# Redistribution of the expert weight loads between the sync and scalar DMA queues in the MoE phase

A Trainium2 kernel in raw Bass, reviewed for correctness before it was run.

## The reference

~~~python
import jax, jax.numpy as jnp
from jax import lax
import numpy as np
D_MODEL = 1024
BATCH = 1
SEQ = 512
DEPTH = 1
DEC_BATCH = 8
DEC_SEQ = 4
PAST_LEN = 512
PAGE_SIZE = 128
HEAD_DIM = 64
ATTN_PATTERNS = ((128, 1), (512, 4), (2048, 16))
N_ATTN_GROUPS = len(ATTN_PATTERNS)
HEADS_PER_GROUP = 4
N_HEADS = N_ATTN_GROUPS * HEADS_PER_GROUP
ATTN_WIDTH = N_HEADS * HEAD_DIM
ATTN_MIX_WIDTH = HEADS_PER_GROUP * HEAD_DIM
ROT_DIM = HEAD_DIM // 4
ROPE_THETA = 500000.0
CONV_CH = D_MODEL // 2
CONV_WIDTH = 31
N_BRANCHES = 2
IN_WIDTH = 3 * ATTN_WIDTH + 2 * CONV_CH + N_BRANCHES * D_MODEL
N_EXPERT_GROUPS = 4
EXPERTS_PER_GROUP = 8
N_EXPERTS = N_EXPERT_GROUPS * EXPERTS_PER_GROUP
TOP_K = 2
D_EXPERT = D_MODEL // 2
MOE_BLOCK = 128
DN_ALPHA = (2 * DEPTH) ** 0.25
DN_BETA = (8 * DEPTH) ** -0.25
LN_EPS = 1e-5
SCALE = HEAD_DIM ** -0.5
NEG_INF = -1e30
kernel_name = "dilated_conv_hier_moe_decoder_step"
def layer_norm(x, g, b):
    xf = x.astype(jnp.float32)
    mu = jnp.mean(xf, -1, keepdims=True)
    var = jnp.mean(jnp.square(xf - mu), -1, keepdims=True)
    return ((xf - mu) * lax.rsqrt(var + LN_EPS) * g.astype(jnp.float32) + b.astype(jnp.float32)).astype(x.dtype)
def partial_rotary(x, pos):
    half = ROT_DIM // 2
    inv_freq = ROPE_THETA ** (-jnp.arange(half, dtype=jnp.float32) / half)
    ang = pos.astype(jnp.float32)[:, None] * inv_freq[None, :]
    cos, sin = jnp.cos(ang)[:, None, :], jnp.sin(ang)[:, None, :]
    xr = x[..., :ROT_DIM].astype(jnp.float32)
    x1, x2 = xr[..., :half], xr[..., half:]
    rot = jnp.concatenate([x1 * cos - x2 * sin, x2 * cos + x1 * sin], -1).astype(x.dtype)
    return jnp.concatenate([rot, x[..., ROT_DIM:]], -1)
def project_inputs(x, w_in, b_in, pos):
    z = x @ w_in + b_in
    sizes = [ATTN_WIDTH] * 3 + [CONV_CH, CONV_CH, N_BRANCHES * D_MODEL]
    q, k, v, ua, ub, gate_logits = jnp.split(z, np.cumsum(sizes)[:-1].tolist(), axis=-1)
    hs = x.shape[:-1] + (N_HEADS, HEAD_DIM)
    q = partial_rotary(q.reshape(hs), pos)
    k = partial_rotary(k.reshape(hs), pos)
    u = ua * jax.nn.sigmoid(ub)
    return q, k, v.reshape(hs), u, gate_logits
def masked_softmax_stats(s):
    m = jnp.max(s, -1, keepdims=True)
    p = jnp.exp(s - m)
    l = jnp.sum(p, -1, keepdims=True)
    return p / l, (m + jnp.log(l))[..., 0]
def dilated_group_prompt(q, k, v, dil, steps):
    B, S, H, E = q.shape
    L = S // dil
    nb = -(-L // steps)
    Lp = nb * steps
    def to_blocks(t):
        t = t.reshape(B, L, dil, H, E).transpose(0, 2, 1, 3, 4)
        t = jnp.pad(t, ((0, 0), (0, 0), (0, Lp - L), (0, 0), (0, 0)))
        return t.reshape(B, dil, nb, steps, H, E)
    qb, kb, vb = to_blocks(q), to_blocks(k), to_blocks(v)
    def with_prev(t):
        prev = jnp.pad(t[:, :, :-1], ((0, 0), (0, 0), (1, 0), (0, 0), (0, 0), (0, 0)))
        return jnp.concatenate([prev, t], axis=3)
    kw, vw = with_prev(kb), with_prev(vb)
    s = jnp.einsum('bdnqhe,bdnkhe->bdnhqk', qb, kw, preferred_element_type=jnp.float32) * SCALE
    qi = jnp.arange(steps)[:, None]
    kj = jnp.arange(2 * steps)[None, :]
    band = (kj >= qi) & (kj <= qi + steps)
    has_prev = (jnp.arange(nb) > 0)[:, None, None] | (kj >= steps)[None]
    mask = (band[None] & has_prev)[:, None]
    p, lse = masked_softmax_stats(jnp.where(mask, s, NEG_INF))
    o = jnp.einsum('bdnhqk,bdnkhe->bdnqhe', p, vw.astype(jnp.float32))
    o = o.reshape(B, dil, Lp, H, E)[:, :, :L].transpose(0, 2, 1, 3, 4).reshape(B, S, H, E)
    lse = jnp.swapaxes(lse, -1, -2).reshape(B, dil, Lp, H)[:, :, :L].transpose(0, 2, 1, 3).reshape(B, S, H)
    return o, lse
def dilated_group_sample(q, k, v, cache_kv, window, dil):
    steps = window // dil
    T = q.shape[1]
    Wb = cache_kv.shape[1]
    full = jnp.concatenate([cache_kv, jnp.stack([k, v], axis=2).astype(cache_kv.dtype)], axis=1)
    idx = Wb + jnp.arange(T)[:, None] - dil * jnp.arange(steps + 1)[None, :]
    valid = idx >= 0
    sel = full[:, jnp.maximum(idx, 0)]
    s = jnp.einsum('bthe,btkhe->bthk', q, sel[:, :, :, 0], preferred_element_type=jnp.float32) * SCALE
    p, lse = masked_softmax_stats(jnp.where(valid[:, None, :], s, NEG_INF))
    o = jnp.einsum('bthk,btkhe->bthe', p, sel[:, :, :, 1].astype(jnp.float32))
    keep = min(window, Wb + T)
    return o, lse, full[:, -keep:]
def combine_groups(outs, lses):
    o = jnp.stack(outs, axis=-3)
    lse = jnp.stack(lses, axis=-2)
    w = jax.nn.softmax(lse, axis=-2)
    mixed = jnp.sum(o * w[..., None], axis=-3)
    return mixed.reshape(mixed.shape[:-2] + (ATTN_MIX_WIDTH,))
def causal_depthwise(u_ext, w_dw, b_dw):
    out = lax.conv_general_dilated(u_ext, w_dw[:, None, :].astype(u_ext.dtype), (1,), 'VALID',
                                   dimension_numbers=('NWC', 'WIO', 'NWC'), feature_group_count=CONV_CH)
    return out + b_dw
def mix_prompt(x, w_in, b_in, w_dw, b_dw):
    S = x.shape[1]
    q, k, v, u, gate_logits = project_inputs(x, w_in, b_in, jnp.arange(S))
    outs, lses, kv_states = [], [], []
    for g, (window, dil) in enumerate(ATTN_PATTERNS):
        hs = slice(g * HEADS_PER_GROUP, (g + 1) * HEADS_PER_GROUP)
        o, lse = dilated_group_prompt(q[:, :, hs], k[:, :, hs], v[:, :, hs], dil, window // dil)
        outs.append(o)
        lses.append(lse)
        kv_states.append(jnp.stack([k[:, :, hs], v[:, :, hs]], axis=2)[:, -min(window, S):])
    attn = combine_groups(outs, lses).astype(x.dtype)
    conv = causal_depthwise(jnp.pad(u, ((0, 0), (CONV_WIDTH - 1, 0), (0, 0))), w_dw, b_dw)
    return attn, conv, gate_logits, kv_states, u[:, -(CONV_WIDTH - 1):]
def mix_sample(x, kv_caches, conv_state, w_in, b_in, w_dw, b_dw):
    T = x.shape[1]
    q, k, v, u, gate_logits = project_inputs(x, w_in, b_in, PAST_LEN + jnp.arange(T))
    outs, lses, kv_states = [], [], []
    for g, (window, dil) in enumerate(ATTN_PATTERNS):
        hs = slice(g * HEADS_PER_GROUP, (g + 1) * HEADS_PER_GROUP)
        o, lse, kv_new = dilated_group_sample(q[:, :, hs], k[:, :, hs], v[:, :, hs], kv_caches[g], window, dil)
        outs.append(o)
        lses.append(lse)
        kv_states.append(kv_new)
    attn = combine_groups(outs, lses).astype(x.dtype)
    u_ext = jnp.concatenate([conv_state.astype(u.dtype), u], axis=1)
    conv = causal_depthwise(u_ext, w_dw, b_dw)
    return attn, conv, gate_logits, kv_states, u_ext[:, -(CONV_WIDTH - 1):]
def hierarchical_moe(h, w_rg, b_rg, w_re, b_re, w_eg, w_eu, w_ed):
    xt = h.reshape(-1, D_MODEL)
    N = xt.shape[0]
    xf = xt.astype(jnp.float32)
    g_logits = xf @ w_rg.astype(jnp.float32) + b_rg.astype(jnp.float32)
    g_sel = jnp.argmax(g_logits, axis=-1)
    p_g = jnp.take_along_axis(jax.nn.softmax(g_logits, -1), g_sel[:, None], 1)
    e_logits = (xf @ w_re.astype(jnp.float32) + b_re.astype(jnp.float32)).reshape(N, N_EXPERT_GROUPS, EXPERTS_PER_GROUP)
    e_logits = jnp.take_along_axis(e_logits, g_sel[:, None, None], 1)[:, 0]
    top_v, top_i = lax.top_k(e_logits, TOP_K)
    gate = p_g * jax.nn.softmax(top_v, -1)
    expert = g_sel[:, None] * EXPERTS_PER_GROUP + top_i
    A = N * TOP_K
    e_flat = expert.reshape(A)
    order = jnp.argsort(e_flat)
    e_s = e_flat[order]
    tok_s = (jnp.arange(A) // TOP_K)[order]
    gate_s = gate.reshape(A)[order]
    counts = jnp.bincount(e_flat, length=N_EXPERTS)
    padded = ((counts + MOE_BLOCK - 1) // MOE_BLOCK) * MOE_BLOCK
    pad_end = jnp.cumsum(padded)
    pad_start = pad_end - padded
    start = jnp.cumsum(counts) - counts
    dest = pad_start[e_s] + jnp.arange(A) - start[e_s]
    n_blocks = -(-A // MOE_BLOCK) + N_EXPERTS
    rows = n_blocks * MOE_BLOCK
    buf = jnp.zeros((rows, D_MODEL), xt.dtype).at[dest].set(xt[tok_s])
    block_expert = jnp.minimum(jnp.searchsorted(pad_end, jnp.arange(n_blocks) * MOE_BLOCK, side='right'), N_EXPERTS - 1)
    def expert_block(args):
        xb, e = args
        return (jax.nn.silu(xb @ w_eg[e]) * (xb @ w_eu[e])) @ w_ed[e]
    yb = lax.map(expert_block, (buf.reshape(n_blocks, MOE_BLOCK, D_MODEL), block_expert)).reshape(rows, D_MODEL)
    y_rows = yb[dest] * gate_s[:, None].astype(yb.dtype)
    out = jnp.zeros((N, D_MODEL), yb.dtype).at[tok_s].add(y_rows)
    return out.reshape(h.shape)
def merge_and_channel_mix(x, attn, conv, gate_logits, conv_ln_g, conv_ln_b, w_conv_out, b_conv_out, w_attn_out,
                          w_o, ln1_g, ln1_b, w_rg, b_rg, w_re, b_re, w_eg, w_eu, w_ed, ln2_g, ln2_b):
    branch_c = jax.nn.silu(layer_norm(conv, conv_ln_g, conv_ln_b)) @ w_conv_out + b_conv_out
    branch_a = attn @ w_attn_out
    g_a, g_c = jnp.split(jax.nn.sigmoid(gate_logits), 2, axis=-1)
    y = (g_a * branch_a + g_c * branch_c) @ w_o
    h = layer_norm(DN_ALPHA * x + y, ln1_g, ln1_b)
    return layer_norm(DN_ALPHA * h + hierarchical_moe(h, w_rg, b_rg, w_re, b_re, w_eg, w_eu, w_ed), ln2_g, ln2_b)
def setup_inputs(seed: int = 0) -> dict:
    key = jax.random.key(seed)
    ks = jax.random.split(key, 32)
    def nrm(k, shape, scale=1.0):
        return scale * jax.random.normal(k, shape, jnp.float32)
    L = DEPTH
    wb = [min(w, PAST_LEN) for w, _ in ATTN_PATTERNS]
    kvs = (HEADS_PER_GROUP, HEAD_DIM)
    return {
        "x_prompt": nrm(ks[0], (BATCH, SEQ, D_MODEL)),
        "x_sample": nrm(ks[1], (DEC_BATCH, DEC_SEQ, D_MODEL)),
        "cache_kv_w128": nrm(ks[2], (L, DEC_BATCH, wb[0], 2) + kvs),
        "cache_kv_w512": nrm(ks[3], (L, DEC_BATCH, wb[1], 2) + kvs),
        "cache_kv_w2048": nrm(ks[4], (L, DEC_BATCH, wb[2], 2) + kvs),
        "state_conv": nrm(ks[5], (L, DEC_BATCH, CONV_WIDTH - 1, CONV_CH), 0.5),
        "w_in": nrm(ks[6], (L, D_MODEL, IN_WIDTH), D_MODEL ** -0.5),
        "b_in": nrm(ks[7], (L, IN_WIDTH), 0.01),
        "w_dw": nrm(ks[8], (L, CONV_WIDTH, CONV_CH), CONV_WIDTH ** -0.5),
        "b_dw": nrm(ks[9], (L, CONV_CH), 0.01),
        "conv_ln_g": 1.0 + nrm(ks[10], (L, CONV_CH), 0.01),
        "conv_ln_b": nrm(ks[11], (L, CONV_CH), 0.01),
        "w_conv_out": nrm(ks[12], (L, CONV_CH, D_MODEL), CONV_CH ** -0.5),
        "b_conv_out": nrm(ks[13], (L, D_MODEL), 0.01),
        "w_attn_out": nrm(ks[14], (L, ATTN_MIX_WIDTH, D_MODEL), ATTN_MIX_WIDTH ** -0.5),
        "w_o": nrm(ks[15], (L, D_MODEL, D_MODEL), DN_BETA * D_MODEL ** -0.5),
        "ln1_g": 1.0 + nrm(ks[16], (L, D_MODEL), 0.01),
        "ln1_b": nrm(ks[17], (L, D_MODEL), 0.01),
        "w_router_group": nrm(ks[18], (L, D_MODEL, N_EXPERT_GROUPS), D_MODEL ** -0.5),
        "b_router_group": nrm(ks[19], (L, N_EXPERT_GROUPS), 0.01),
        "w_router_expert": nrm(ks[20], (L, D_MODEL, N_EXPERTS), D_MODEL ** -0.5),
        "b_router_expert": nrm(ks[21], (L, N_EXPERTS), 0.01),
        "w_expert_gate": nrm(ks[22], (L, N_EXPERTS, D_MODEL, D_EXPERT), D_MODEL ** -0.5),
        "w_expert_up": nrm(ks[23], (L, N_EXPERTS, D_MODEL, D_EXPERT), D_MODEL ** -0.5),
        "w_expert_down": nrm(ks[24], (L, N_EXPERTS, D_EXPERT, D_MODEL), DN_BETA * D_EXPERT ** -0.5),
        "ln2_g": 1.0 + nrm(ks[25], (L, D_MODEL), 0.01),
        "ln2_b": nrm(ks[26], (L, D_MODEL), 0.01),
    }
def reference(x_prompt, x_sample, cache_kv_w128, cache_kv_w512, cache_kv_w2048, state_conv, w_in, b_in, w_dw,
              b_dw, conv_ln_g, conv_ln_b, w_conv_out, b_conv_out, w_attn_out, w_o, ln1_g, ln1_b, w_router_group,
              b_router_group, w_router_expert, b_router_expert, w_expert_gate, w_expert_up, w_expert_down,
              ln2_g, ln2_b):
    y_prompt, y_sample = x_prompt, x_sample
    kvp = [[], [], []]
    kvs = [[], [], []]
    convp, convs = [], []
    for l in range(DEPTH):
        tail = (conv_ln_g[l], conv_ln_b[l], w_conv_out[l], b_conv_out[l], w_attn_out[l], w_o[l], ln1_g[l], ln1_b[l],
                w_router_group[l], b_router_group[l], w_router_expert[l], b_router_expert[l], w_expert_gate[l],
                w_expert_up[l], w_expert_down[l], ln2_g[l], ln2_b[l])
        a, c, gl, kv_new, conv_new = mix_prompt(y_prompt, w_in[l], b_in[l], w_dw[l], b_dw[l])
        y_prompt = merge_and_channel_mix(y_prompt, a, c, gl, *tail)
        for g in range(N_ATTN_GROUPS):
            kvp[g].append(kv_new[g])
        convp.append(conv_new)
        caches = (cache_kv_w128[l], cache_kv_w512[l], cache_kv_w2048[l])
        a, c, gl, kv_new, conv_new = mix_sample(y_sample, caches, state_conv[l], w_in[l], b_in[l], w_dw[l], b_dw[l])
        y_sample = merge_and_channel_mix(y_sample, a, c, gl, *tail)
        for g in range(N_ATTN_GROUPS):
            kvs[g].append(kv_new[g])
        convs.append(conv_new)
    kv_w128_prompt = jnp.stack(kvp[0])
    kv_w512_prompt = jnp.stack(kvp[1])
    kv_w2048_prompt = jnp.stack(kvp[2])
    conv_prompt = jnp.stack(convp)
    kv_w128_sample = jnp.stack(kvs[0])
    kv_w512_sample = jnp.stack(kvs[1])
    kv_w2048_sample = jnp.stack(kvs[2])
    conv_sample = jnp.stack(convs)
    return (y_prompt, y_sample, kv_w128_prompt, kv_w512_prompt, kv_w2048_prompt, conv_prompt,
            kv_w128_sample, kv_w512_sample, kv_w2048_sample, conv_sample)
_drawn_inputs = setup_inputs
def setup_inputs(seed=0):
    import zlib
    import numpy as np
    out = dict(_drawn_inputs(seed))
    spreads = {}
    factors = {'b_in': 5.443,
     'b_dw': 5.793,
     'conv_ln_g': 8.0,
     'conv_ln_b': 8.0,
     'b_conv_out': 7.525,
     'ln1_g': 3.571,
     'b_router_group': 6.779,
     'b_router_expert': 8.0,
     'ln2_g': 5.565,
     'ln2_b': 5.604}
    for name, (base, spread) in spreads.items():
        noise = np.random.default_rng([zlib.crc32(name.encode()), seed]).standard_normal(out[name].shape)
        drawn = base * np.exp(spread * noise) if base else spread * noise
        out[name] = __import__('jax').numpy.asarray(drawn.astype(out[name].dtype))
    for name, factor in factors.items():
        out[name] = (out[name] * factor).astype(out[name].dtype)
    return out
~~~

## The kernel before

This version passed the check below.

Parts that the change does not touch are left out, as marked.

~~~python
from contextlib import ExitStack
import numpy as np
import concourse.bass as bass
from concourse import mybir
from concourse.alu_op_type import AluOpType as ALU
F32 = mybir.dt.float32
F32R = mybir.dt.float32r
BF16 = mybir.dt.bfloat16
I32 = mybir.dt.int32
ACT = mybir.ActivationFunctionType
AX_X = mybir.AxisListType.X
P = 128
D = 1024
KD = D // P
SEQ, NB, NT = 512, 8, 4
NS = NB * NT
N = SEQ + NS
HALF = N // 2
IN_W = 5376
MT = IN_W // P
Q0, K0, V0, UA0, UB0, G0 = 0, 6, 12, 18, 22, 26
CT = 4
CC = CT * P
TAPS = 31
PAD = TAPS - 1
HEADS, HD = 4, 64
WIN = (128, 512, 2048)
PAST = 512
ALPHA = 2 ** 0.25
EPS = 1e-5
SCALE = HD ** -0.5
NEG = -1e30
NGRP, NPER = 4, 8
NE = NGRP * NPER
FE = 512
KF = FE // P
BLK = 96
OVER = (2 * N) // BLK
NBLK = NE + OVER
LEVELS = (N - 1) // BLK
SLOTS = 3
R = 32
RB = BLK // R
GROUPS = P // R
QD, QF = D // GROUPS, FE // GROUPS
LOOP = range(3, 27)
SLOT_USES = [len(range(s, NE, 3)) for s in range(3)]
OOB = 1 << 20
TILES = [(t * P, min(P, N - t * P)) for t in range((N + P - 1) // P)]
NTT = len(TILES)
SKEYS = 3 * P + 3 * NS
PKEYS = SEQ + 2 * P
def constants():
    half = HD // 8
    order = np.arange(SEQ).reshape(P, 4).T.ravel()
    pos = np.concatenate([order, np.tile(PAST + np.arange(NT), NB)]).astype(np.float32)
# ... lines 57 to 68 left out
    rows = np.tile(np.concatenate([np.arange(BLK), np.arange(NBLK), np.arange(NE)]).astype(np.float32), (P, 1))
    p = np.arange(P)
    masks = []
    for r in range(4):
        t, key = 4 * p[:, None] + r, order[None, :]
        masks.append((key <= t) & (key >= t - WIN[0]))
    masks.append(p[None, :] <= p[:, None])
    masks.append((p[None, :] <= p[:, None]) & ((p[:, None] - p[None, :]) % 4 == 0))
    pmask = np.where(np.concatenate(masks, 1), 0.0, NEG).astype(np.float32)
    b, t = (p // 8) % NB, (p // 2) % NT
    col, new = np.arange(P)[None, :], np.arange(NS)[None, :]
    own, nt = new // NT == b[:, None], new % NT
    smask = np.concatenate([col >= t[:, None], col >= 0 * t[:, None], col % 4 == t[:, None],
                            own & (nt <= t[:, None]), own & (nt == t[:, None]), own & (nt == t[:, None])], 1)
    smask = np.where(smask, 0.0, NEG).astype(np.float32)
    token = np.zeros((P, 2, NTT), np.float32)
    for i in range(NTT):
        token[:, 0, i], token[:, 1, i] = 1 + i * P + p, i
    return np.concatenate([cos, sin, eye, rot, before, rows, token.reshape(P, -1), pmask, smask], 1)
C_COS, C_SIN = 0, N
C_EYE = 2 * N
C_ROWS = C_EYE + 3 * P
NROWS = BLK + NBLK + NE + 2 * NTT
C_PM = C_ROWS + NROWS
C_SM = C_PM + 4 * SEQ + 2 * P
C_END = C_SM + SKEYS
def build(nc, a, o):
    y_prompt, y_sample, kv0p, kv1p, kv2p, conv_p, kv0s, kv1s, kv2s, conv_s = o
    h_dram = nc.dram_tensor("h_rows", [N, D], F32, kind="Internal").ap()
    y_dram = nc.dram_tensor("expert_rows", [N, D], F32, kind="Internal").ap()
    caches = [a["cache_kv_w128"][0], a["cache_kv_w512"][0], a["cache_kv_w2048"][0]]
    const = a["constants"]
    w_pairs = a["w_in_pairs"]
    gu_d = a["gate_up_rows"].rearrange("e c p x -> (e c) p x")
    dn_d = a["down_rows"].rearrange("e p (c x) -> e c p x", c=2)
    x_p, x_s = a["x_prompt"][0].rearrange("(p r) d -> p r d", r=4), a["x_sample"].rearrange("b t d -> (b t) d")
    y_p = y_prompt[0].rearrange("(p r) d -> p r d", r=4)
    with ExitStack() as ctx:
        def sb(name, cols, dt=F32, parts=P):
            return ctx.enter_context(nc.sbuf_tensor(name, [parts, cols], dt))
        def sem(name):
            return ctx.enter_context(nc.semaphore(name))
        with nc.sbuf_tensor("region_a", [P, 12288], F32) as ea, nc.sbuf_tensor("region_b", [P, 12288], F32) as eb, nc.sbuf_tensor("z_conv_gates", [P, (MT - V0 - 6) * N], F32) as z2, \
             nc.sbuf_tensor("x_columns", [P, KD * N], F32) as xt_t, nc.sbuf_tensor("scratch", [P, 3256], F32) as sc, \
             nc.sbuf_tensor("attn_columns", [P, 2 * N], F32) as at_t:
            pass
        ea_split = sb("region_a_split", 12288, F32R)
        eb_split, z_split = sb("region_b_split", 12288, F32R), sb("z_split", (MT - V0 - 6) * N, F32R)
        xt_split, sc_split = sb("x_columns_split", KD * N, F32R), sb("scratch_split", 3256, F32R)
        at_split = sb("attn_columns_split", 2 * N, F32R)
        vt_t = sb("value_rows", 3072)
        wa_t = sb("w_attn", 2048)
        ci = sb("const_small", 3 * P + NROWS)
        colb = sb("column_vectors", 62 + TAPS * CT)
        row_gate = colb[:, 0:RB * NBLK].rearrange("p (r b) -> p r b", r=RB)
        small = sb("small", 44)
        gidx = sb("token_rows", NBLK, I32)
        over_i = sb("further_blocks", OVER + 1, I32)
        over_idx = sb("block_rows", 2 * SLOTS, I32)
        ps = ctx.enter_context(nc.psum_tensor("ps", [P, 8, 512], F32))
        eye, rot, before = ci[:, 0:P], ci[:, P:2 * P], ci[:, 2 * P:3 * P]
        iota_r = ci[:, 3 * P:3 * P + BLK]
        iota_b = ci[:, 3 * P + BLK:3 * P + BLK + NBLK]
        iota_e = ci[:, 3 * P + BLK + NBLK:3 * P + BLK + NBLK + NE]
        token = ci[:, 3 * P + BLK + NBLK + NE:].rearrange("p (k t) -> p k t", k=2)
        bdw_c, clg_c, clb_c, bco_c = (colb[:, i:i + 8] for i in (42, 46, 50, 54))
        wdw_c = colb[:, 62:62 + TAPS * CT]
        zqkv = ea[:, 0:18 * N].rearrange("p (m n) -> p m n", n=N)
# ... lines 137 to 154 left out
        SPLIT = 26 - 2
        XQ, XK = 4, KD // 4
# ... lines 157 to 165 left out
        WHOLE = 4
# ... lines 167 to 219 left out
        NK = 2 * NTT
# ... lines 221 to 230 left out
        COUNT_BANK = [3] * (NTT - 1) + [7]
        LAST_ORDER = [NTT - 1, *range(NTT - 1)]
# ... lines 233 to 247 left out
        ohr_ov = at_t[:, 0:NK * BLK].rearrange("p (i r) -> p i r", r=BLK)
        gu_place = [[eb[:, 8192:12288], ea[:, 8192:12288]], [ea[:, 0:4096], ea[:, 4096:8192]], [eb[:, 0:4096], eb[:, 4096:8192]]]
        dn_place = [z2[:, 4096:8192], z2[:, 8192:12288], z2[:, 0:4096]]
        xg = [xt_t[0:BLK, s * D:(s + 1) * D] for s in range(SLOTS)]
        yo = [vt_t[0:BLK, s * D:(s + 1) * D] for s in range(SLOTS)]
# ... lines 253 to 293 left out
        rmax, rexp, mset, cnt_ps, sel_set, idx_ps, idx_set = (
            sem(x) for x in ("rmax", "rexp", "mset", "cnt_ps", "sel_set", "idx_ps", "idx_set"))
        gu_loaded = [[sem(f"gate_up{c}_loaded{s}") for c in range(2)] for s in range(SLOTS)]
        dn_loaded = [sem(f"down_loaded{s}") for s in range(SLOTS)]
        over_chain = sem("over_chain")
        gathered = [sem(f"gathered{s}") for s in range(SLOTS)]
        scattered = [sem(f"scattered{s}") for s in range(SLOTS)]
        idx_set_e, xgt_sb, gu_ps, g_act, hid_sb, hcols_sb, dn_ps, yo_act, yo_dve = (
            sem(x) for x in ("idx_copied", "xgt_sb", "gate_up_ps", "gate_act", "hid_sb", "hcols_sb", "down_ps", "yo_act", "yo_dve"))
        ov_load = sem("ov_load")
        over_done = sem("over_done")
        fin_loaded = [sem(f"fin_loaded{t}") for t in range(NTT)]
# ... lines 306 to 309 left out
        block = ctx.enter_context(nc.Block())
        fh = [gu_place[0][0][:, t * D:(t + 1) * D] for t in range(4)] + [gu_place[0][1][:, 0:D]]
        g2row, b2row = gu_place[0][1][:, D:2 * D], gu_place[0][1][:, 2 * D:3 * D]
        U_PAIRS = [0, 2, 1, 3]
        U_TILES = [2 * pair + c for pair in U_PAIRS for c in range(2)]
# ... lines 315 to 332 left out
        STORES = 3 + 1 + NT + 3 * NT
        @block.sync
        def _(sp_e):
# ... lines 336 to 356 left out
            def copy_batch(b):
                for g, dst in enumerate((kv0s, kv1s, kv2s)):
                    w = caches[g].shape[1]
                    keep = dst.shape[2] - NT
                    src = caches[g][bass.ds(b, 1), w - keep:w].rearrange("o s two h e -> (o s two h e)").rearrange("(c f) -> c f", c=32)
                    sp_e.dma_start(dst[0, bass.ds(b, 1), 0:keep].rearrange("o s two h e -> (o s two h e)").rearrange("(c f) -> c f", c=32), src).then_inc(copied, 16)
                sp_e.dma_start(conv_s[0, bass.ds(b, 1), 0:PAD - NT].rearrange("o s c -> (o s c)").rearrange("(c f) -> c f", c=16),
                               a["state_conv"][0, bass.ds(b, 1), NT:PAD].rearrange("o s c -> (o s c)").rearrange("(c f) -> c f", c=16)).then_inc(copied, 16)
            for h in range(XQ):
                part = slice(XK * h, XK * (h + 1))
                sp_e.dma_start(wring[:, 0, part, :], w_pairs[UA0 // 2].rearrange("p (k n) -> p k n", k=KD)[:, part, :]).then_inc(x_loaded[h], 16)
                load_x(h)
            for j in range(1, 4):
                if j >= 2:
                    sp_e.wait_ge(tile_mm, 2 * (j - 1))
                load_pair(j, UA0 // 2 + U_PAIRS[j])
            with sp_e.Fori(0, 4) as i:
                for s in range(2):
                    sp_e.wait_ge(tile_mm, 4 * i + 2 * s + 6)
                    sp_e.dma_start(wring[:, s].rearrange("p k n -> p (k n)"), w_pairs[bass.ds(2 * i + s, 1)].rearrange("o p x -> p (o x)")).then_inc(win_loaded[s], 16)
                    copy_batch(2 * i + s)
            sp_e.wait_ge(tile_mm, 22)
            load_pair(12, 8)
            for g in range(8):
                if g < 2:
                    sp_e.wait_ge(tile_mm, 24 + 2 * g)
                else:
                    sp_e.wait_ge(gate_mm, 4 * (g - 1))
                load_pair(13 + g, (G0 + gate_column(2 * g)) // 2)
            store_rows()
            sp_e.wait_ge(so_sb, 1)
            sp_e.dma_start(wa, a["w_attn_out"][0].rearrange("(k p) n -> p k n", p=P)).then_inc(wa_loaded, 16)
            sp_e.wait_ge(gate_mm, 32)
            sp_e.wait_ge(stored, 16 * STORES)
            sp_e.dma_start(wco, a["w_conv_out"][0].rearrange("(k p) n -> p k n", p=P)).then_inc(wco_loaded, 16)
            sp_e.dma_start(wo, a["w_o"][0].rearrange("(k p) n -> p k n", p=P)).then_inc(wo_loaded, 16)
            def load_gates(e, s, c):
                sp_e.dma_start(gu_place[s][c], gu_d[bass.ds(2 * e + c, 1)].rearrange("o p x -> p (o x)")).then_inc(gu_loaded[s][c], 16)
            def load_down(e, s):
                sp_e.dma_start(dn_place[s][:, 0:2048], dn_d[bass.ds(e, 1), 0].rearrange("o p x -> p (o x)")).then_inc(dn_loaded[s], 16)
            load_gates(0, 0, 0)
            sp_e.wait_ge(at_sb, 4)
            for t in range(NTT):
                c0, n = TILES[t]
                if t == 0:
                    sp_e.dma_start(g1row, a["ln1_g"][0].partition_broadcast(P)).then_inc(rows1_loaded, 16)
                    sp_e.dma_start(b1row, a["ln1_b"][0].partition_broadcast(P)).then_inc(rows1_loaded, 16)
                    sp_e.dma_start(wrv[:, :, 0:4], a["w_router_group"][0].rearrange("(k p) n -> p k n", p=P)).then_inc(wr_loaded, 16)
                    sp_e.dma_start(wrv[:, :, 4:36], a["w_router_expert"][0].rearrange("(k p) n -> p k n", p=P)).then_inc(wr_loaded, 16)
                if t >= 2:
                    sp_e.wait_ge(y_used, t - 1)
                src = x_p[:, t, :] if t < 4 else x_s
                sp_e.dma_start(xrow[0:n, t % 2, :], src).then_inc(xrow_loaded[t % 2], 16)
                if t == 1:
                    sp_e.wait_ge(x_split, XQ + 6)
                    load_gates(0, 0, 1)
            sp_e.wait_ge(y_ps, NTT + 1)
            for s in range(2):
                sp_e.wait_ge(krow_stored[s], 16 * 3)
            load_gates(1, 1, 0)
            sp_e.wait_ge(gathered[0], 16)
            load_down(0, 0)
            load_gates(2, 2, 0)
            load_down(1, 1)
            load_down(2, 2)
            def following(e, s):
                sp_e.wait_ge(gu_ps, RB * e + RB)
                load_gates(e + 3, s, 0)
                sp_e.wait_ge(dn_ps, RB * e + RB)
                load_down(e + 3, s)
            for e in range(LOOP.start):
                following(e, e)
            with sp_e.Fori(LOOP.start // 3, LOOP.stop // 3) as i:
                for s in range(SLOTS):
                    following(3 * i + s, s)
            following(27, 0)
            following(28, 1)
            sp_e.wait_ge(gu_ps, RB * (NE - 1))
            sp_e.dma_start(g2row, a["ln2_g"][0].partition_broadcast(P)).then_inc(rows2_loaded, 16)
            sp_e.dma_start(b2row, a["ln2_b"][0].partition_broadcast(P)).then_inc(rows2_loaded, 16)
            sp_e.wait_ge(idx_set, 1)
            sp_e.wait_ge(dn_ps, RB * NE)
            sp_e.wait_ge(over_set, 1)
            count = sp_e.value_load(over_i[0:1, OVER:OVER + 1], min_val=0, max_val=OVER)
            with sp_e.If(count > 0):
                with sp_e.Fori(0, count) as i:
                    e = sp_e.value_load(over_i[0:1, bass.ds(i, 1)], min_val=0, max_val=NE - 1)
                    for c in range(2):
                        sp_e.dma_start(gu_place[1][c], gu_d[bass.ds(2 * e + c, 1)].rearrange("o p x -> p (o x)")).then_inc(ov_load, 16)
                        sp_e.dma_start(dn_place[1][:, c * 2048:(c + 1) * 2048], dn_d[bass.ds(e, 1), c].rearrange("o p x -> p (o x)")).then_inc(ov_load, 16)
                    sp_e.wait_ge(scattered[0], 16 * i + 16 * (SLOT_USES[0] + 1))
                    sp_e.sem_inc(sp_steps, 1)
            sp_e.wait_ge(over_done, 1)
            for t in LAST_ORDER:
                c0, n = TILES[t]
                sp_e.dma_start(fh[t][0:n], y_dram[c0:c0 + n]).then_inc(fin_loaded[t], 16)
            for turn, t in enumerate(LAST_ORDER):
                c0, n = TILES[t]
                sp_e.wait_ge(fdone, turn + 1)
                dst = y_p[:, t, :] if t < 4 else y_sample.rearrange("b t d -> (b t) d")
                sp_e.dma_start(dst, fh[t][0:n]).then_inc(y_stored, 16)
            sp_e.wait_ge(y_stored, 16 * NTT)
        @block.tensor
        def _(pe):
            def project(n, s, c, whole=True):
                pe.wait_ge(tile_free, n + 1)
                for half in range(2):
                    cols = slice(half * HALF, (half + 1) * HALF)
                    out, tile = ps[:, 2 * c + half, 0:HALF], slice(c * P, (c + 1) * P)
                    for k in range(KD):
                        if whole:
                            last = pe.matmul(out, wring[:, s, k, tile], xt[:, k, cols], start=k == 0, stop=k == KD - 1)
                            continue
                        pe.matmul(out, w_hi[:, s, k, tile], x_hi[:, k, cols], start=k == 0, stop=False)
                        pe.matmul(out, w_hi[:, s, k, tile], x_lo[:, k, cols], start=False, stop=False)
                        last = pe.matmul(out, w_lo[:, s, k, tile], x_hi[:, k, cols], start=False, stop=k == KD - 1)
                last.then_inc(tile_mm, 1)
            def project_split(n, s, c):
                pe.wait_ge(w_split, n - 1)
                project(n, s, c, whole=False)
            pe.wait_ge(pads_set, 1)
            for i in range(10):
                pe.matmul(ps[:, 7, 0:P], onesm, onesm, start=True, stop=True)
# ... lines 480 to 799 left out
                                         ohg[0:n, i // NTT, i % NTT, :], start=i == 0, stop=i == NK - 1)
            last.then_inc(idx_ps, 1)
            def gate_up(e, s, weights, ready):
                for r in range(RB):
                    pe.wait_ge(xgt_sb, RB * e + r + 1)
                    if not (isinstance(e, int) and e == 0):
                        pe.wait_ge(hid_sb, RB * e + r + 1 - RB)
                    for c in range(2):
                        if r == 0:
                            ready(c)
                        w = weights[c].rearrange("p (k j n) -> p k j n", k=4, j=GROUPS)
                        for k in range(4):
                            for j in range(GROUPS):
                                last = pe.matmul(ps[j * R:(j + 1) * R, r, 0:2 * QF], ecols[s][:, r, 4 * c + k, :], w[:, k, j, :],
                                                 start=c + k == 0, stop=c + k == 4)
                    last.then_inc(gu_ps, 1)
            def down(e, weights, ready):
                w = weights.rearrange("p (k j d) -> p k j d", k=KF, j=GROUPS)
                ready()
                for r in range(RB):
                    pe.wait_ge(hcols_sb, RB * e + r + 1)
                    if not (isinstance(e, int) and e == 0):
                        if r < 2:
                            pe.wait_ge(yo_act, 2 * e + r - 1)
                        else:
                            pe.wait_ge(yo_dve, e)
                    for k in range(KF):
                        for j in range(GROUPS):
                            last = pe.matmul(ps[j * R:(j + 1) * R, RB + r, 0:QD], hcols[:, r, k * R:(k + 1) * R], w[:, k, j, :],
                                             start=k == 0, stop=k == KF - 1)
                    last.then_inc(dn_ps, 1)
            def expert(e, s, rounds):
                gate_up(e, s, gu_place[s], lambda c: pe.wait_ge(gu_loaded[s][c], 16 * rounds))
                down(e, dn_place[s], lambda: pe.wait_ge(dn_loaded[s], 32 * rounds))
            def keep_running(n):
                for i in range(n):
                    pe.matmul(ps[:, 5, :].rearrange("p (a b) -> p a b", b=P), onesb, onesb.unsqueeze(1).broadcast_to([P, 4, P]), start=True, stop=True)
            pe.wait_ge(idx_set, 1)
            keep_running(20)
            for e in range(LOOP.start):
                expert(e, e, 1)
            with pe.Fori(LOOP.start // 3, LOOP.stop // 3) as i:
                for s in range(SLOTS):
                    expert(3 * i + s, s, i + 1)
            for e in range(LOOP.stop, NE):
                expert(e, e % SLOTS, e // SLOTS + 1)
            pe.wait_ge(over_set, 1)
            count = pe.value_load(over_i[0:1, OVER:OVER + 1], min_val=0, max_val=OVER)
            with pe.If(count > 0):
                for i in range(NK):
                    n = TILES[i % NTT][1]
                    pe.matmul(over_at[0:BLK, RB, :], ohr_ov[0:n, i, :], ohb[0:n, i, 0, :], start=i == 0, stop=i == NK - 1)
                for r in range(RB):
                    for i in range(NK):
                        n = TILES[i % NTT][1]
                        for j in range(GROUPS):
                            last = pe.matmul(over_at[j * R:(j + 1) * R, r, :], ohr_ov[0:n, i, r * R:(r + 1) * R],
                                             ohb[0:n, i, 1, :], start=i == 0, stop=i == NK - 1)
                last.then_inc(idx_ps, 1)
                with pe.Fori(0, count) as i:
                    pe.wait_ge(ov_load, 64 * i + 64)
                    gate_up(i + NE, 0, gu_place[1], lambda c: None)
                    down(i + NE, dn_place[1], lambda: None)
        @block.scalar
        def _(ac):
            ac.sem_inc(tile_free, 2)
            for h in range(XQ):
                ac.wait_ge(x_loaded[h], 32)
                ac.copy(x_hi[:, XK * h:XK * (h + 1), :], xt[:, XK * h:XK * (h + 1), :]).then_inc(x_high, 1)
            ac.dma_start(colb[:, :], a["columns"]).then_inc(columns_loaded, 16)
            ac.dma_start(cst.rearrange("p c b s -> p (c b s)"), a["state_columns"]).then_inc(state_loaded, 16)
            def evacuate(n, c, dst, bias, func):
                ac.wait_ge(tile_mm, n + 1)
                ac.activation(dst.rearrange("p (h n) -> p h n", h=2), ps[:, 2 * c:2 * c + 2, 0:HALF], func, bias=bias).then_inc(tile_free, 1)
            def high(s, c, first_use):
                if c == 0:
                    ac.wait_ge(win_loaded[s], first_use)
                tile = slice(c * P, (c + 1) * P)
                ac.copy(w_hi[:, s, :, tile], wring[:, s, :, tile]).then_inc(w_high, 1)
            high(1, 0, 16)
            ac.dma_start(ci[:, :], const[:, C_EYE:C_PM]).then_inc(ci_loaded, 16)
            ac.dma_start(trig, const[:, C_COS:C_COS + 2 * N]).then_inc(trig_loaded, 16)
            ac.dma_start(smask, const[:, C_SM:C_END]).then_inc(mask_loaded, 16)
            ac.dma_start(br[:, 0:4], a["b_router_group"][0].partition_broadcast(P)).then_inc(br_loaded, 16)
            ac.dma_start(br[:, 4:36], a["b_router_expert"][0].partition_broadcast(P)).then_inc(br_loaded, 16)
            ac.dma_start(pmask, const[:, C_PM:C_SM]).then_inc(mask_loaded, 16)
            high(1, 1, 16)
            ac.wait_ge(columns_loaded, 16)
            for n in range(8):
                if n % 2 == 0 and n >= 2:
                    j = n // 2 + 1
                    for c in range(2):
                        high(j % 2, c, 16 * (j // 2 + j % 2))
                evacuate(n, n % 2, zr[:, U_TILES[n], :], colb[:, UA0 + U_TILES[n]:UA0 + U_TILES[n] + 1], ACT.Identity if U_TILES[n] < CT else ACT.Sigmoid)
            with ac.Fori(0, 4) as i:
                for j in range(4):
                    if j % 2 == 0:
                        for c in range(2):
                            high((j // 2 + 1) % 2, c, 16 * i + 48)
                    evacuate(8 + 4 * i + j, j % 2, ea[:, bass.ds((4 * i + j) * N, N)], colb[:, bass.ds(4 * i + j, 1)], ACT.Identity)
            def gate_high_part(t):
                j = 13 + t // 2
# ... lines 902 to 1001 left out
            ac.wait_ge(wo_loaded, 16)
            def out_high(j):
                ac.copy(wo_hi[:, 2 * j:2 * j + 2, :], wo[:, 2 * j:2 * j + 2, :]).then_inc(w_high, 1)
            for j in range(3):
                out_high(j)
            for m in range(KD):
                if m == 6:
                    ac.wait_ge(x_split, XQ + 4)
                    out_high(3)
                if m == KD - 1:
                    ac.wait_ge(x_split, XQ + KD - 1)
                ac.wait_ge(merged, m + 1)
                ac.copy(ga_hi[m], ga[m]).then_inc(x_high, 1)
            def columns_out(t):
                c1, n1 = TILES[t]
                ac.wait_ge(ht_ps, t + 1)
                if t >= 1:
                    ac.wait_ge(lg_ps, t)
                ac.copy(hcol[:, :, 0:n1], ps[:, 4:6, :].rearrange("p b (k c) -> p (b k) c", k=4)[:, :, 0:n1]).then_inc(ht_sb, 1)
            def root(t):
                n = TILES[t][1]
                ac.wait_ge(hvar, t + 1)
                ac.activation(sd[t % 2][0:n], var_e[t % 2][0:n], ACT.Sqrt).then_inc(hsd, 1)
            root(0)
            root(1)
            columns_out(0)
            columns_out(1)
            for t in range(2, NTT):
                root(t)
                columns_out(t)
            ac.wait_ge(y_ps, NTT + 1)
            for s in range(2):
                ac.wait_ge(krow_stored[s], 16 * 3)
            def load_gates(e, s):
                ac.dma_start(gu_place[s][1], gu_d[bass.ds(2 * e + 1, 1)].rearrange("o p x -> p (o x)")).then_inc(gu_loaded[s][1], 16)
            def load_down(e, s):
                ac.dma_start(dn_place[s][:, 2048:4096], dn_d[bass.ds(e, 1), 1].rearrange("o p x -> p (o x)")).then_inc(dn_loaded[s], 16)
            load_gates(1, 1)
            ac.wait_ge(rmax, 1)
            ac.activation(rt_g3, rt_g3, ACT.Exp).then_inc(rexp, 1)
            ac.wait_ge(rmax, 2)
            ac.activation(rt_d, rt_d, ACT.Exp).then_inc(rexp, 1)
            ac.wait_ge(cnt_ps, 3)
            ac.copy(cnt, ps[:, 3, NTT * NE:(NTT + 1) * NE]).then_inc(rexp, 1)
            ac.wait_ge(gathered[0], 16)
            load_down(0, 0)
            load_gates(2, 2)
            load_down(1, 1)
            load_down(2, 2)
            def silu(e):
                for r in range(RB):
                    ac.wait_ge(gu_ps, RB * e + r + 1)
                    if not (isinstance(e, int) and e == 0):
                        ac.wait_ge(hid_sb, RB * e + r + 1 - RB)
                    ac.activation(act_g[:, r, :], ps[:, r, 0:QF], ACT.Silu).then_inc(g_act, 1)
            def rows_back(e, s, before):
                for r in range(2):
                    ac.wait_ge(dn_ps, RB * e + r + 1)
                    if r == 0 and before is not None:
                        ac.wait_ge(scattered[s], 16 * before)
                    for j in range(GROUPS):
                        last = ac.copy(yo[s][r * R:(r + 1) * R, j * QD:(j + 1) * QD], ps[j * R:(j + 1) * R, RB + r, 0:QD])
                    last.then_inc(yo_act, 1)
            def expert(e, s, before, load=True):
                silu(e)
                if load:
                    load_gates(e + 3, s)
                rows_back(e, s, before)
                if load:
                    ac.wait_ge(dn_ps, RB * e + RB)
                    load_down(e + 3, s)
            for e in range(LOOP.start):
                expert(e, e, None)
            with ac.Fori(LOOP.start // 3, LOOP.stop // 3) as i:
                for s in range(SLOTS):
                    expert(3 * i + s, s, i)
            for e in range(LOOP.stop, NE):
                expert(e, e % SLOTS, e // SLOTS, e + 3 < NE)
            ac.wait_ge(idx_set, 1)
            ac.wait_ge(over_set, 1)
            count = ac.value_load(over_i[0:1, OVER:OVER + 1], min_val=0, max_val=OVER)
            with ac.If(count > 0):
                with ac.Fori(0, count) as i:
                    silu(i + NE)
                    rows_back(i + NE, 0, i + SLOT_USES[0])
            def last_sums(turn):
                t = LAST_ORDER[turn]
                n = TILES[t][1]
                ac.wait_ge(fin_loaded[t], 16)
                ac.activation(unused_rows[0:n], fh[t][0:n], ACT.Identity, accum_out=fin_sum[t][0:n]).then_inc(fsum, 1)
                ac.wait_ge(fsum, 2 * turn - 1)
                ac.activation(fin_mean[t][0:n], fin_sum[t][0:n], ACT.Identity, scale=-1.0 / D).then_inc(fsum, 1)
                ac.wait_ge(fsum, 2 * turn)
                ac.activation(unused_rows[0:n], fh[t][0:n], ACT.Square, bias=fin_mean[t][0:n], accum_out=fin_squares[t][0:n]).then_inc(fsquares, 1)
            def last_root(turn):
                n = TILES[LAST_ORDER[turn]][1]
                ac.wait_ge(hvar, NTT + turn + 1)
                ac.activation(sd[turn % 2][0:n], var_e[turn % 2][0:n], ACT.Sqrt).then_inc(hsd, 1)
            for turn in range(NTT):
                if turn >= 1:
# ... lines 1102 to 1104 left out
        def _(ve):
# ... lines 1106 to 1120 left out
            def conv_parts(blocks):
                for c in blocks:
                    yield c, acc[:, c, 0:SEQ], lambda k, c=c: uext[:, c, bass.ds(k, SEQ)] if not isinstance(k, int) else uext[:, c, k:k + SEQ]
                for c in blocks:
                    yield (c, acc[:, c, SEQ:N].rearrange("p (b t) -> p b t", t=NT),
                           lambda k, c=c: sext[:, c, :, bass.ds(k, NT)] if not isinstance(k, int) else sext[:, c, :, k:k + NT])
            def convolve(first):
                blocks, begun = range(first, first + 2), 2 * TAPS * first
# ... lines 1129 to 1139 left out
                with ve.Fori(1, TAPS) as k:
                    for j, (c, dst, win) in enumerate(conv_parts(blocks)):
                        ve.wait_ge(conv_step, 4 * k + j - 3 + begun)
                        ve.scalar_tensor_tensor(dst, win(k), wdw_c[:, bass.ds(k * CT + c, 1)], dst, ALU.mult, ALU.add).then_inc(conv_step, 1)
                ve.wait_ge(conv_step, begun + 4 * TAPS)
            convolve(0)
            convolve(2)
            ve.nop().then_inc(conv_done, 1)
            v2 = lambda t: t.rearrange("p (h n) -> p h n", h=2)
            def rotate(m):
                if m == 0:
# ... lines 1151 to 1425 left out
            def column_of(e):
                return slice(e, e + 1) if isinstance(e, int) else bass.ds(e, 1)
            def turn_rows(e, s, r):
                for q in range(GROUPS):
                    last = ve.transpose(ecols[s][q * R:(q + 1) * R, r, :, :].rearrange("p k c -> p (k c)"), xg[s][r * R:(r + 1) * R, q * QD:(q + 1) * QD])
                last.then_inc(xgt_sb, 1)
            def hidden(e, r):
                ve.wait_ge(g_act, RB * e + r + 1)
                ve.scalar_tensor_tensor(hid[:, r, :], ps[:, r, QF:2 * QF], row_gate[:, r, column_of(e)], act_g[:, r, :], ALU.mult, ALU.mult).then_inc(hid_sb, 1)
                if not (isinstance(e, int) and e == 0):
                    ve.wait_ge(dn_ps, RB * e + r + 1 - RB)
                ve.wait_ge(hid_sb, RB * e + r + 1)
                ve.transpose(hcols[:, r, :], hid[:, r, :]).then_inc(hcols_sb, 1)
            def rows_back(e, s, before):
                ve.wait_ge(dn_ps, RB * e + RB)
                if before is not None:
                    ve.wait_ge(scattered[s], 16 * before)
# ... lines 1443 to 1505 left out
        def _(po):
# ... lines 1507 to 1562 left out
            def gather(s, col, done, copied_sem, value):
# ... lines 1564 to 1570 left out
                po.indirect_dma_start(out=xg[s], out_offset=None, in_=h_dram,
                                      in_offset=bass.IndirectOffsetOnAxis(ap=index, axis=0),
                                      bounds_check=N - 1, oob_is_err=False).then_inc(done, 16)
            def scatter(s, col, done, copied_sem, value):
# ... lines 1575 to 1580 left out
                po.sem_inc(pool_steps, 1)
                po.indirect_dma_start(out=y_dram, out_offset=bass.IndirectOffsetOnAxis(ap=index, axis=0),
                                      in_=yo[s], in_offset=None, bounds_check=N - 1, oob_is_err=False, compute_op=ALU.add).then_inc(done, 16)
            po.wait_ge(xg_zero, 1)
            for s in range(SLOTS):
                gather(s, slice(s, s + 1), gathered[s], None, None)
            def ahead(e, s):
# ... lines 1588 to 1590 left out
                else:
                    gather(s, bass.ds(e + 3, 1), gathered[s], idx_set_e, 2 * e - 5)
            def back(e, s, value, landed):
                if landed is not None:
# ... lines 1595 to 1597 left out
                po.sem_inc(pool_steps, 1)
                scatter(s, slice(e, e + 1) if isinstance(e, int) else bass.ds(e, 1), scattered[s], idx_set_e, value)
            ahead(0, 0)
            ahead(1, 1)
# ... lines 1602 to 1619 left out
            with po.If(count > 0):
                po.wait_ge(over_set, 2)
                with po.Fori(0, count) as i:
                    gather(0, bass.ds(i + NE, 1), gathered[0], idx_set_e, 2 * i + 2 * len(LOOP) + 1)
                    po.wait_ge(yo_act, 2 * i + 2 * NE + 2)
                    po.wait_ge(yo_dve, i + NE + 1)
                    po.sem_inc(pool_steps, 1)
                    scatter(0, bass.ds(i + NE, 1), scattered[0], idx_set_e, 2 * i + 2 * len(LOOP) + 2)
                    po.wait_ge(scattered[0], 16 * i + 16 * (SLOT_USES[0] + 1))
                    po.sem_inc(pool_steps, 1)
# ... lines 1630 to 1634 left out
INPUTS = ['x_prompt', 'x_sample', 'cache_kv_w128', 'cache_kv_w512', 'cache_kv_w2048', 'state_conv', 'w_conv_out', 'w_attn_out', 'w_o',
          'ln1_g', 'ln1_b', 'w_router_group', 'b_router_group', 'w_router_expert', 'b_router_expert', 'ln2_g', 'ln2_b']
OUTPUTS = [(1, SEQ, D), (NB, NT, D), (1, 1, 128, 2, 4, 64), (1, 1, 512, 2, 4, 64), (1, 1, 512, 2, 4, 64), (1, 1, PAD, CC),
           (1, NB, 128, 2, 4, 64), (1, NB, 512, 2, 4, 64), (1, NB, 516, 2, 4, 64), (1, NB, PAD, CC)]
def laid_out(inputs):
    by_column = lambda v: np.asarray(v).reshape(-1, P).T
    x = np.concatenate([inputs["x_prompt"][0].reshape(P, 4, D).transpose(1, 0, 2).reshape(SEQ, D), inputs["x_sample"].reshape(NS, D)])
    w_in = inputs["w_in"][0].reshape(KD, P, IN_W // 256, 256).transpose(2, 1, 0, 3).reshape(IN_W // 256, P, KD * 256)
# ... lines 1643 to 1655 left out
    gate_up = gate_up.transpose(0, 2, 1, 4, 3, 5, 6, 7).reshape(NE, 2, P, KD * FE)
    down = inputs["w_expert_down"][0].reshape(NE, GROUPS, KF, R, D).transpose(0, 1, 3, 2, 4).reshape(NE, P, KF * D)
    return {"gate_up_rows": gate_up, "down_rows": down, "cache_tiles": tiles, "x_columns": x.reshape(N, KD, P).transpose(2, 1, 0).reshape(P, KD * N), "w_in_pairs": w_in, "columns": columns, "state_columns": state}
def kernel(**inputs):
    from concourse import bacc
# ... lines 1661 to 1665 left out
    for name in [*INPUTS, "x_columns", "w_in_pairs", "columns", "state_columns", "cache_tiles", "gate_up_rows", "down_rows"]:
        arrays["in_" + name] = np.ascontiguousarray(inputs[name])
        args[name] = nc.dram_tensor("in_" + name, arrays["in_" + name].shape, F32, kind="ExternalInput").ap()
    arrays["in_constants"] = constants()
    args["constants"] = nc.dram_tensor("in_constants", arrays["in_constants"].shape, F32, kind="ExternalInput").ap()
    outs = [nc.dram_tensor(f"out_{i}", shape, F32, kind="ExternalOutput").ap() for i, shape in enumerate(OUTPUTS)]
# ... lines 1672 to 1675 left out
~~~

## The change

Outside the overflow loop, the change gives each issuing engine one kind of expert weight. The sync queue now fetches both gate/up halves of every expert, and the scalar queue fetches each expert's down matrix as one whole 128 x 4096 transfer instead of two half-width pieces on two queues. The sync engine then refills a slot as soon as `gu_ps` shows that the gate/up matmuls are finished, without also waiting for the down phase. The counts on `dn_loaded` and `ov_load` are lowered to match the smaller number of transfers.

~~~diff
--- before.py
+++ after.py
@@ -99,9 +99,9 @@
     caches = [a["cache_kv_w128"][0], a["cache_kv_w512"][0], a["cache_kv_w2048"][0]]
     const = a["constants"]
     w_pairs = a["w_in_pairs"]
     gu_d = a["gate_up_rows"].rearrange("e c p x -> (e c) p x")
-    dn_d = a["down_rows"].rearrange("e p (c x) -> e c p x", c=2)
+    dn_d = a["down_rows"]
     x_p, x_s = a["x_prompt"][0].rearrange("(p r) d -> p r d", r=4), a["x_sample"].rearrange("b t d -> (b t) d")
     y_p = y_prompt[0].rearrange("(p r) d -> p r d", r=4)
     with ExitStack() as ctx:
         def sb(name, cols, dt=F32, parts=P):
@@ -391,10 +391,8 @@
             sp_e.dma_start(wco, a["w_conv_out"][0].rearrange("(k p) n -> p k n", p=P)).then_inc(wco_loaded, 16)
             sp_e.dma_start(wo, a["w_o"][0].rearrange("(k p) n -> p k n", p=P)).then_inc(wo_loaded, 16)
             def load_gates(e, s, c):
                 sp_e.dma_start(gu_place[s][c], gu_d[bass.ds(2 * e + c, 1)].rearrange("o p x -> p (o x)")).then_inc(gu_loaded[s][c], 16)
-            def load_down(e, s):
-                sp_e.dma_start(dn_place[s][:, 0:2048], dn_d[bass.ds(e, 1), 0].rearrange("o p x -> p (o x)")).then_inc(dn_loaded[s], 16)
             load_gates(0, 0, 0)
             sp_e.wait_ge(at_sb, 4)
             for t in range(NTT):
                 c0, n = TILES[t]
@@ -413,18 +411,16 @@
             sp_e.wait_ge(y_ps, NTT + 1)
             for s in range(2):
                 sp_e.wait_ge(krow_stored[s], 16 * 3)
             load_gates(1, 1, 0)
+            load_gates(1, 1, 1)
             sp_e.wait_ge(gathered[0], 16)
-            load_down(0, 0)
             load_gates(2, 2, 0)
-            load_down(1, 1)
-            load_down(2, 2)
+            load_gates(2, 2, 1)
             def following(e, s):
                 sp_e.wait_ge(gu_ps, RB * e + RB)
                 load_gates(e + 3, s, 0)
-                sp_e.wait_ge(dn_ps, RB * e + RB)
-                load_down(e + 3, s)
+                load_gates(e + 3, s, 1)
             for e in range(LOOP.start):
                 following(e, e)
             with sp_e.Fori(LOOP.start // 3, LOOP.stop // 3) as i:
                 for s in range(SLOTS):
@@ -442,9 +438,9 @@
                 with sp_e.Fori(0, count) as i:
                     e = sp_e.value_load(over_i[0:1, bass.ds(i, 1)], min_val=0, max_val=NE - 1)
                     for c in range(2):
                         sp_e.dma_start(gu_place[1][c], gu_d[bass.ds(2 * e + c, 1)].rearrange("o p x -> p (o x)")).then_inc(ov_load, 16)
-                        sp_e.dma_start(dn_place[1][:, c * 2048:(c + 1) * 2048], dn_d[bass.ds(e, 1), c].rearrange("o p x -> p (o x)")).then_inc(ov_load, 16)
+                    sp_e.dma_start(dn_place[1], dn_d[bass.ds(e, 1)].rearrange("o p x -> p (o x)")).then_inc(ov_load, 16)
                     sp_e.wait_ge(scattered[0], 16 * i + 16 * (SLOT_USES[0] + 1))
                     sp_e.sem_inc(sp_steps, 1)
             sp_e.wait_ge(over_done, 1)
             for t in LAST_ORDER:
@@ -829,9 +825,9 @@
                                              start=k == 0, stop=k == KF - 1)
                     last.then_inc(dn_ps, 1)
             def expert(e, s, rounds):
                 gate_up(e, s, gu_place[s], lambda c: pe.wait_ge(gu_loaded[s][c], 16 * rounds))
-                down(e, dn_place[s], lambda: pe.wait_ge(dn_loaded[s], 32 * rounds))
+                down(e, dn_place[s], lambda: pe.wait_ge(dn_loaded[s], 16 * rounds))
             def keep_running(n):
                 for i in range(n):
                     pe.matmul(ps[:, 5, :].rearrange("p (a b) -> p a b", b=P), onesb, onesb.unsqueeze(1).broadcast_to([P, 4, P]), start=True, stop=True)
             pe.wait_ge(idx_set, 1)
@@ -856,9 +852,9 @@
                             last = pe.matmul(over_at[j * R:(j + 1) * R, r, :], ohr_ov[0:n, i, r * R:(r + 1) * R],
                                              ohb[0:n, i, 1, :], start=i == 0, stop=i == NK - 1)
                 last.then_inc(idx_ps, 1)
                 with pe.Fori(0, count) as i:
-                    pe.wait_ge(ov_load, 64 * i + 64)
+                    pe.wait_ge(ov_load, 48 * i + 48)
                     gate_up(i + NE, 0, gu_place[1], lambda c: None)
                     down(i + NE, dn_place[1], lambda: None)
         @block.scalar
         def _(ac):
@@ -1031,22 +1027,18 @@
                 columns_out(t)
             ac.wait_ge(y_ps, NTT + 1)
             for s in range(2):
                 ac.wait_ge(krow_stored[s], 16 * 3)
-            def load_gates(e, s):
-                ac.dma_start(gu_place[s][1], gu_d[bass.ds(2 * e + 1, 1)].rearrange("o p x -> p (o x)")).then_inc(gu_loaded[s][1], 16)
             def load_down(e, s):
-                ac.dma_start(dn_place[s][:, 2048:4096], dn_d[bass.ds(e, 1), 1].rearrange("o p x -> p (o x)")).then_inc(dn_loaded[s], 16)
-            load_gates(1, 1)
+                ac.dma_start(dn_place[s], dn_d[bass.ds(e, 1)].rearrange("o p x -> p (o x)")).then_inc(dn_loaded[s], 16)
             ac.wait_ge(rmax, 1)
             ac.activation(rt_g3, rt_g3, ACT.Exp).then_inc(rexp, 1)
             ac.wait_ge(rmax, 2)
             ac.activation(rt_d, rt_d, ACT.Exp).then_inc(rexp, 1)
             ac.wait_ge(cnt_ps, 3)
             ac.copy(cnt, ps[:, 3, NTT * NE:(NTT + 1) * NE]).then_inc(rexp, 1)
             ac.wait_ge(gathered[0], 16)
             load_down(0, 0)
-            load_gates(2, 2)
             load_down(1, 1)
             load_down(2, 2)
             def silu(e):
                 for r in range(RB):
@@ -1063,10 +1055,8 @@
                         last = ac.copy(yo[s][r * R:(r + 1) * R, j * QD:(j + 1) * QD], ps[j * R:(j + 1) * R, RB + r, 0:QD])
                     last.then_inc(yo_act, 1)
             def expert(e, s, before, load=True):
                 silu(e)
-                if load:
-                    load_gates(e + 3, s)
                 rows_back(e, s, before)
                 if load:
                     ac.wait_ge(dn_ps, RB * e + RB)
                     load_down(e + 3, s)
~~~

## The check

The check is the build for the chip, then a run in the instruction-level simulator with its race detector on. The run must end, and the outputs must be finite and agree with the reference within bounds. The ways it can end:

A. it passes
B. a data race: two accesses to the same memory (SBUF, PSUM or DRAM) that nothing orders, a PSUM bank conflict among them
C. a semaphore race: a wait that different increments can meet, or an increment or clear that is not ordered with a wait and can change what the wait sees
D. deadlock or hang: instructions wait on each other for ever, whether the build finds the cycle, the simulator stops, or the run times out
E. NaN or inf turns up in an output or on the way
F. wrong values: finite, but they differ from the reference by more than the check allows
G. a read of memory that was never written or still holds another tile's data, or an access out of bounds
H. the build refuses the kernel: no space, an operand or instruction that the hardware rules do not allow, or a check of the builder such as low-precision accumulation
I. the chip stops the program with an error

## The review, before the run

**Down weights, layout.** `down_rows` is built as `reshape(NE, P, KF * D)`, which is [32, 128, 4096]. `dn_d[bass.ds(e, 1)].rearrange("o p x -> p (o x)")` gives [128, 4096], the width of each `dn_place`. The old split put column half c at `c * 2048`, so one full-row copy leaves the same bytes in the same places. `down` reads the slot unchanged.

**`dn_loaded`.** There is one transfer of 16 per use of a slot, and PE waits for `16 * rounds`. Slot 0 serves experts 0, 3, ..., 30, so rounds run from 1 to 11. The Fori gives `i + 1` for i = 1..8, and the tail gives `e // SLOTS + 1`, which is 10 or 11. Scalar issues loads 0, 1 and 2 first, then e+3 for e = 0..28, so all 32 are covered. Each refill follows `ac.wait_ge(dn_ps, RB * e + RB)`, after PE's last read of the slot. No second increment can be in flight on the same semaphore.

**`gu_loaded[s][1]`.** The first load for slot 0 was already on sync (`load_gates(0, 0, 1)` at t == 1). Slots 1 and 2 now get theirs from sync. `following` issues both halves for e+3, with e = 0..2, 3..26, 27 and 28, reaching expert 31. That is one increment of 16 per round per half, against `16 * rounds`. The guard is `sp_e.wait_ge(gu_ps, RB * e + RB)`. `gu_ps` rises after the c = 1 matmuls of each r, so both halves have been read by then.

**Dropped `dn_ps` wait on sync.** It only guarded the down half that sync no longer writes. The final rows go to slot 0 after `gu_ps` reaches 93, which covers expert 30, the last user of that slot. The overflow still waits for `dn_ps` at 96 before it touches slot 1.

**First loads over older data.** Scalar now also writes the low halves of `dn_place`. It waits for `y_ps`, `krow_stored`, `rmax`, `cnt_ps` and `gathered[0]`. Sync's earlier `stored` wait reaches scalar through the `wco` load, PE and `y_ps`. `load_gates(2, 2, 1)` keeps the `gathered[0]` guard, and the gather depends on the routing results.

The place of least trust is `load_gates(1, 1, 1)` into `ea[:, 4096:8192]`. Scalar used to issue it after its own `hvar` and `ht_ps` waits. Sync has only `y_ps >= NTT + 1` and `krow_stored`. A layer-norm scratch in that half would now be exposed, and the placement lines are not shown. The adjacent half `ea[:, 0:4096]` was already loaded by sync under exactly those waits. The old scalar load also came before scalar's `rmax` and `cnt_ps` waits and before any wait of its own for h rows to be stored. Both facts point to operands of the output projection, which `y_ps` covers.

**Overflow.** Each trip has two gate/up loads and one down load, 48 in all, and PE waits for `48 * i + 48`. The next trip's loads follow the `scattered[0]` wait, so trips do not mix. Scalar and PE have finished with slot 1 by `dn_ps` 96.

**Deadlock.** Sync waits only for gate/up of e, whose weights were issued earlier. Scalar's down refill is at the same point as before, after `rows_back(e)`. PE's waits for `hid_sb`, `yo_act` and `yo_dve` are unchanged. No new cycle appears.

**Loop ends and names.** Each changed Fori body on sync and scalar ends in a DMA or in the existing `sem_inc`, so no wait is left hanging. No visible call remains to sync's `load_down` or scalar's `load_gates`.

**Build.** The indices `2 * e + c` and `bass.ds(e, 1)` have forms already used here. Full 4096-column fp32 rows match the existing gate loads, and no SBUF is added.

**Numerics.** The operands, matmul order and dtypes are untouched.

Chances: A 91%, B 4%, C 1%, D 1%, E 0.5%, F 1%, G 0.5%, H 0.5%, I 0.5%.

Forecast: A

## The result

The version passed the check. It also gave the right result on a Trainium2 chip.

## Which parts matter

Each of these was run through the same check:

- the change without its part at lines 395 to 421 (from `def load_down(e, s):`) of the kernel before: was refused by the build ("ValueError: Input dims and shape must have the same length. input_dims = [["o"], ["p"], ["x"]], input_shape = [1, 4096] /   line 1665, in kernel: build(nc, args, outs) /   line 334, in build: @block.sync")
- the change without its part at lines 860 to 1039 (from `pe.wait_ge(ov_load, 64 * i + 64)`) of the kernel before: was refused by the build ("ValueError: Input dims and shape must have the same length. input_dims = [["o"], ["p"], ["x"]], input_shape = [1, 4096] /   line 1665, in kernel: build(nc, args, outs) /   line 859, in build: @block.scalar")

## Why

The version keeps every count equal to its wait and keeps each refill behind the last read of its slot. Five places carried the risk.

**`dn_loaded`.** Each use of a slot now brings one transfer of 16, and PE waits with `pe.wait_ge(dn_loaded[s], 16 * rounds)`. Slot 0 is used 11 times (experts 0, 3, ..., 30), so its last wait is for 176, exactly what arrives. Scalar issues the refill after `ac.wait_ge(dn_ps, RB * e + RB)`, and PE reached that `dn_ps` value only after passing the wait for the current round. No later round can therefore add to the count while PE waits.

A small slip would be to leave `32 * rounds`. Expert 0's `down` would ask for 32 with only 16 issued. Scalar's second load of slot 0 comes after `rows_back(0)`, which waits for `dn_ps`, which PE would raise only later in that `down`. Both would stop for ever (not run).

**`gu_loaded[s][1]`.** Sync issues all of these loads now. `following` runs for e = 0..28, loads e+3, and so reaches expert 31. The order is kept by `sp_e.wait_ge(gu_ps, RB * e + RB)`: `last.then_inc(gu_ps, 1)` sits after both values of c, so both halves have been read. That is the same threshold scalar's `silu` met before its old load. If the scalar `load_gates` calls had stayed as well, two transfers would have written one half and the count would have run ahead (not run).

**The dropped `dn_ps` wait on sync.** It protected the half of `dn_place` that sync used to write. Sync writes no down matrix in the main loop now. Later writes in the sync stream have orders of their own: the row loads into `fh` wait for `over_done`. The final-norm vectors overwrite slot 0 after `gu_ps` reaches 93, which covers expert 30. The overflow waits for `dn_ps` at 96 before it writes slot 1. Had the down load stayed on sync under the `gu_ps` wait alone, it could have overwritten a matrix PE was still reading (not run).

**`ov_load`.** A trip makes two gate/up transfers and one down transfer, 48 in all, against `pe.wait_ge(ov_load, 48 * i + 48)`. Sync then waits for `scattered[0]`, for 192 on the first trip, so trips do not overlap. A wait left at 64 would have hung the first overflow trip: sync would wait for a scatter that needs PE's result (not run).

**First loads over older data.** Scalar now writes the low half of each `dn_place`, behind its waits on `y_ps`, `krow_stored` and `gathered[0]`. Sync writes `ea[:, 4096:8192]` behind the same `y_ps` and `krow_stored` waits that already guarded `ea[:, 0:4096]`. The check, with its race detector on, accepted both moves.

Two runs undid one part each. Both were refused by the build with the "Input dims and shape must have the same length" error, one in `block.sync` and one in `block.scalar`. They show that the three-dimensional `dn_d` and the places that index it must change together. They say nothing about the semaphore counts.

The evidence does not settle whether the checked inputs made `count > 0`, so the `ov_load` change may not have run. It also does not show what last used `ea[:, 4096:8192]`, because those lines are left out. No timing is shown, so any gain is open.

## On a chip

A simulator pass covers the order of accesses in the runs it made. It leaves open how the chip spreads each larger transfer over its DMA engines, where the Trainium skill's "DMA: Bandwidth & Descriptors" page says only the full count means that all the data has landed. Every changed wait asks for a full count, and the version did give the right result on a Trainium2 chip; whether that run entered the overflow loop is not shown.

## The review in hindsight

The forecast of A was right. The deciding step was the matching of increments to waits for each semaphore: one transfer of 16 per use against `16 * rounds`, three transfers against `48 * i + 48`, and `following` counted up to expert 31. The other deciding step was asking what the removed `dn_ps` wait had protected: "It only guarded the down half that sync no longer writes."

There is one real weakness. For `load_gates(1, 1, 1)` the review argued from the neighbouring half, "already loaded by sync under exactly those waits", and from the old scalar load's place before the `rmax` and `cnt_ps` waits. The first shows the waits suffice for `ea[:, 0:4096]`; neither is proof for `ea[:, 4096:8192]`, which may have other last users. The review marked this as the place of least trust, and the race detector reported no race there in the run. The review also did not say that the overflow counts might go untested when `count` is 0.

## What to carry to other kernels

When transfers move between issuing engines, recount each semaphore as increments per use against the wait, over prologue, loop and tail. For every wait that is removed, name the bytes it protected and check that this engine no longer touches them before another order holds. For every moved transfer, compare the waits that the new issuer has already passed with those of the old one. When a view changes its number of dimensions, change every place that indexes it, as the two refused builds show.
